# A change to a kernel

A Trainium2 kernel in raw Bass. Each change is traced through the code before it is run; then its result is given, and at the end why.

## The inputs

From the reference program:

~~~python
D_MODEL = 1024
BATCH = 1
SEQ = 256
DEPTH = 1
DEC_BATCH = 8
DEC_SEQ = 4
PAST_LEN = 2048
PAGE_SIZE = 128
D_MIX = D_MODEL
S5_WIDTH = D_MIX // 4
S5_GROUP = 16
S5_GROUPS = S5_WIDTH // S5_GROUP
S5_STATE = 64
RG_WIDTH = D_MIX // 4
RG_BLOCKS = 8
RG_BLOCK = RG_WIDTH // RG_BLOCKS
RG_CONV = 4
RG_C = 8.0
ML_WIDTH = D_MIX // 2
ML_HEADS = 4
ML_DK = ML_WIDTH // ML_HEADS
ML_DV = ML_WIDTH // ML_HEADS
ML_CHUNK = 64
N_EXPERTS = 32
TOP_K = 4
D_FF = D_MODEL
SWIGLU_LIMIT = 7.0
SWIGLU_ALPHA = 1.702
MOE_BLOCK = 128
EPS = 1e-5
IN_SIZES = (S5_WIDTH, RG_WIDTH, RG_WIDTH, ML_WIDTH, ML_WIDTH, ML_WIDTH, ML_WIDTH, ML_HEADS, ML_HEADS)
N_IN = sum(IN_SIZES)
IN_SPLITS = tuple(int(s) for s in np.cumsum(IN_SIZES)[:-1])
kernel_name = "hybrid_s5_rglru_mlstm_moe_step"
F32 = jnp.float32
~~~

The reference program's inputs, by name, type and shape:

~~~text
x_prompt: float32 [1, 256, 1024]
x_sample: float32 [8, 4, 1024]
state_s5_re: float32 [1, 8, 16, 64]
state_s5_im: float32 [1, 8, 16, 64]
state_rg_h: float32 [1, 8, 256]
state_rg_conv: float32 [1, 8, 3, 256]
state_ml_c: float32 [1, 8, 4, 128, 128]
state_ml_n: float32 [1, 8, 4, 128]
state_ml_m: float32 [1, 8, 4]
norm1_g: float32 [1, 1024]
w_in: float32 [1, 1024, 2824]
s5_lambda_re: float32 [1, 16, 64]
s5_lambda_im: float32 [1, 16, 64]
s5_log_step: float32 [1, 16]
s5_b_re: float32 [1, 16, 64, 16]
s5_b_im: float32 [1, 16, 64, 16]
s5_c_re: float32 [1, 16, 16, 64]
s5_c_im: float32 [1, 16, 16, 64]
s5_d: float32 [1, 256]
s5_glu_w: float32 [1, 256, 256]
s5_glu_b: float32 [1, 256]
rg_conv_w: float32 [1, 4, 256]
rg_conv_b: float32 [1, 256]
rg_wa: float32 [1, 8, 32, 32]
rg_ba: float32 [1, 256]
rg_wx: float32 [1, 8, 32, 32]
rg_bx: float32 [1, 256]
rg_lambda: float32 [1, 256]
ml_gate_bias: float32 [1, 8]
ml_norm_g: float32 [1, 512]
w_out: float32 [1, 1024, 1024]
norm2_g: float32 [1, 1024]
router_w: float32 [1, 1024, 32]
router_b: float32 [1, 32]
exp_w1: float32 [1, 32, 1024, 2048]
exp_b1: float32 [1, 32, 2048]
exp_w2: float32 [1, 32, 1024, 1024]
exp_b2: float32 [1, 32, 1024]
final_norm_g: float32 [1024]
~~~

## The kernel

This version passes the check below. Parts that the changes do not touch are left out, as marked.

~~~python
from contextlib import ExitStack
import math
import concourse.bass as bass
from concourse import mybir
ALU = mybir.AluOpType
ACT = mybir.ActivationFunctionType
AX = mybir.AxisListType
F32 = mybir.dt.float32
BF16 = mybir.dt.bfloat16
I32 = mybir.dt.int32
U32 = mybir.dt.uint32
D = 1024
KD = D // 128
TP, NB, NT = 256, 8, 4
TS = NB * NT
T = TP + TS
TILES = [(0, 128), (128, 128), (256, 32)]
# ... lines 18 to 21 left out
NE, TOPK, FF = 32, 4, 1024
NPAIR = NE // 2
# ... lines 24 to 27 left out
CH = 4096
# ... lines 29 to 37 left out
FILLS, _fills_of = {}, [0] * 8
# ... lines 39 to 41 left out
        FILLS[name] = (b, _fills_of[b])
# ... lines 43 to 56 left out
_place(["nT", "wo2", "wo10", "h2T0", "h2T1", "h2T4", "h2T5", "wo11", "lg", "cum02", "h2T2", "h2T3", "lg1", "cum1"],
# ... lines 58 to 94 left out
def build_program(nc, a, o):
    ctx = ExitStack()
    with ctx:
        def sb(name, shape, dt=F32):
            return ctx.enter_context(nc.sbuf_tensor(name, shape, dt))
# ... lines 100 to 108 left out
        iota_e = sb("iota_e", [128, NE])
# ... lines 110 to 114 left out
        psum = ctx.enter_context(nc.psum_tensor("psum", [128, 8, 512], F32))
        def carve(base, shape):
            region, at = base
            n = math.prod(shape[1:])
            v = region[0:shape[0], at:at + n]
            if len(shape) == 3:
                v = v.rearrange("p (x y) -> p x y", x=shape[1])
            if len(shape) == 4:
                v = v.rearrange("p (x y z) -> p x y z", x=shape[1], y=shape[2])
            base[1] += n
            assert base[1] <= region.shape[1], (shape, base[1])
            return v
        mx = ExitStack()
        def ms(name, shape, dt=F32):
            return mx.enter_context(nc.sbuf_tensor(name, shape, dt))
# ... lines 130 to 137 left out
        rb = [rgb[:], 0]
        xc, rr, ri, rt, gate = (carve(rb, [128, 2, T]) for _ in range(5))
        hT = ms("hT", [128, KD, T])
# ... lines 141 to 168 left out
        v_tok, v2 = carve(ra, [128, 2, H, 129]), carve(ra, [128, 129])
        E, E2 = carve(ra, [128, H, 384]), carve(ra, [128, TS])
        qm = carve(ra, [128, H, NB * (TS + NT)])
        assert ra[1] <= CH
        ra[1] = CH
        kw, k2 = carve(ra, [128, 2, H, 128]), carve(ra, [128, 128])
        stS, smpS, scS = carve(ra, [128, H, 384]), carve(ra, [128, TS]), carve(ra, [128, H, TS])
        rb = [ring_a[:], 6 * CH + 2 * H * NB - NB * 129]
        assert H * NB + 4 * CH + ra[1] <= rb[1]
        vw = carve(rb, [128, NB, 129])
        rb = [ra[0], H * 129 * 3]
        pt1, pt2 = carve(rb, [128, J5, 128]), carve(rb, [128, J5, 128])
        b_in = carve(rb, [128, 2, J5, C5])
        b_t = carve(rb, [128, 2, J5, C5])
        BB = carve(rb, [128, 2 * J5, 2, C5])
        c_in = carve(rb, [128, 4, P5])
        CBk = carve(rb, [128, 4, 2 * P5])
        vrow, srow, prow = carve(rb, [128, 128]), carve(rb, [128, 128]), carve(rb, [128, 128])
        nuS = qkT[:, 0:9 * 129].rearrange("p (i v) -> p i v", v=129)
        rb = [ring_a[:], 0]
        c0 = carve(rb, [128, H * NB, 129]).rearrange("p (h b) v -> p h b v", h=H)
        rb = [ring[:, 3, :], 0]
        w_ir, s_first_two = carve(rb, [128, 2, 2, T]), carve(rb, [128, 2, 2, T])
        wB, wax = carve(rb, [128, 4, 128]), carve(rb, [128, 2, 2, 128])
        decay_1, xpS, wgate = carve(rb, [128, T]), carve(rb, [128, 2, NB, 3 + NT]), carve(rb, [128, KD, 32])
        gate_parts, part_sums = t_dve[:], sm[:, 18, :]
        rb = [x1[:].rearrange("p i n -> p (i n)"), 0]
        o_tok, o2 = carve(rb, [128, 2, 512]), carve(rb, [128, 128])
        bias_in = carve(rb, [128, 768])
        bias_parts = carve(rb, [128, 3 * 384]).bitcast(BF16).rearrange("p (w n) -> p w n", w=3)
        rb[1] = 9 * 128
        products = carve(rb, [128, 2, T])
        squares = products[:, 0, 0:128]
        rb[1] = 9 * 128 + 768
        decays = [t_dve[:], decay_1] + [carve(rb, [128, T]) for _ in range(4)]
        rb = [xn[:].rearrange("p i n -> p (i n)"), 0]
        cP = carve(rb, [128, H, 129])
        rb[1] = 0
        s_next_two = carve(rb, [128, 2, 2, T])
        rb[1] = 3 * D - (T + 10 * 128)
        assert rb[1] >= 2 * 2 * T
        s_of = lambda j: (s_first_two if j % 4 < 2 else s_next_two)[:, j % 2]
        rows, rtok, stage = carve(rb, [128, T]), carve(rb, [128, 3, 128]), carve(rb, [128, 7, 128])
        mx.close()
        ring_b = sb("ring_b", [128, 2, CH])
# ... lines 214 to 220 stand in the diff
        g2b, gfb = sb("g2b", [128, D]), sb("gfb", [128, D])
        lg = sb("lg", [128, 3, NE])
        top = sb("top", [128, 3, 8])
        topi = sb("topi", [128, 3, 8], U32)
        topf = sb("topf", [128, 3, 8])
        gk = sb("gk", [128, 3, 8])
        gts = sb("gts", [128, 3, NE])
        mskb = sb("mskb", [128, 3, NE], BF16)
        slot = sb("slot", [128, NPAIR + 1, 3, 2])
        sgate = sb("sgate", [128, NPAIR + 1, 3, 2])
        selb = sb("selb", [128, 2, SLOTS], BF16)
        xg = sb("xg", [128, KD, 2, 128])
        aT = sb("aT", [128, 8, 128])
        sgt = sb("sgt", [128, T])
        S = sb("S", [128, 2, 3, 2, SLOTS])
# ... lines 236 to 241 stand in the diff
        g2_halves, row_halves = halves_of(g2b[:]), [halves_of(xn[:, i, :]) for i in range(3)]
        parts0 = (g2_halves[0], row_halves[2][0], row_halves[0][1])
        parts1 = (g2_halves[1], row_halves[2][1], row_halves[0][0])
        parted = yb[:].bitcast(BF16).rearrange("p x (y n) -> p (x y) n", y=2)
        aT_bf = aT[:].rearrange("p c n -> p (c n)").bitcast(BF16)
        second2 = aT_bf[:, 0:D]
        S_first = aT_bf[:, D:D + 2 * 3 * 2 * SLOTS].rearrange("p (u i x s) -> p u i x s", u=2, i=3, x=2)
        def half_of(v, h):
            return v[:, 512 * h:512 * h + 512]
        def by_chunk(v):
            return v.rearrange("p (k j s) -> p k s j", k=2, s=2)
        def chunks(part):
            return part.rearrange("p (k s j) -> p k s j", k=2, s=2)
        Sb = S[:].rearrange("p u i x s -> p (u i x s)").bitcast(BF16)[:, 0:2 * 3 * 2 * SLOTS].rearrange(
            "p (u i x s) -> p u i x s", u=2, i=3, x=2)
        sems = {}
        def sem(name):
            if name not in sems:
                sems[name] = ctx.enter_context(nc.semaphore(name))
            return sems[name]
# ... lines 262 to 270 left out
            assert counted[line] == VALUES[name][counted[name] - 1], (line, name)
            return sem(line)
        filled = [sem(f"filled{b}") for b in range(8)]
        drained = [sem(f"drained{b}") for b in range(8)]
        def bank(name):
            return psum[:, FILLS[name][0], :]
        def await_fill(eng, name):
            eng.wait_ge(filled[FILLS[name][0]], FILLS[name][1] + 1)
        def await_bank(pe, name):
            if FILLS[name][1]:
                pe.wait_ge(drained[FILLS[name][0]], FILLS[name][1])
        def ends_fill(ins, name):
            ins.then_inc(filled[FILLS[name][0]], 1)
        def vec(name, k=None):
            r, n = VEC[name]
            return vecs[:, r:r + n] if k is None else vecs[:, r + k:r + k + 1]
        ctx.enter_context(nc.allow_non_contiguous_dma(reason="a few rows of single values"))
        block = ctx.enter_context(nc.Block())
        def w_in_cols(c0_, n):
            return a["w_in"][0][:, c0_:c0_ + n].rearrange("(k p) n -> p k n", p=128)
        def slot_view(s, n):
            return ring[:, s, 0:KD * n].rearrange("p (k n) -> p k n", k=KD)
        WCH = [(U0, 512), (GR0, 512), (1024, 512), (1536, 512), (2048, 512), (2560, 256)]
        W1_STEPS, STEPS = KD, 12
        DEPTH = 8
        UNITS = [(0, 0), (1, 0), (0, 1), (1, 1), (2, None)]
        END_UNITS = [(0, 0), (0, 1), (1, 0), (1, 1), (2, None)]
        ADDED = (2, 4, 8)
        ADDS = 8
        SPARE = 4
        def step_slot(il, opening=False):
            s = il if opening and il < SPARE else (il - 1) % DEPTH
            return s, (ring[:, s, :] if s < 6 else ring_b[:, s - 6, :])
        def slot_filled(il, opening=False):
            s = step_slot(il, opening)[0]
            return sem(f"step_loaded{s}"), 16 if opening and il < SPARE else 16 * ((il - 1) // DEPTH) + 16
# ... lines 307 to 310 left out
        def load_vector(eng, name, src):
            r, n = VEC[name]
            eng.dma_start(vrow[r:r + n, :], src).then_inc(sem("vec_loaded"), 16)
        @block.sync
        def _(sp):
            def load_step(pair, il, narrow=False, end=False, opening=False):
                which = il % STEPS
                s, place = step_slot(il, opening)
                w1, x, kk = which < W1_STEPS, which % 2, which // 2
                if narrow:
                    place = place.rearrange("p (x n) -> p x n", x=2)
                    if w1:
                        src = a["exp_w1"][0][bass.ds(pair * 2, 2), 256 * kk:256 * kk + 256, :].rearrange("x (p s) n -> p x s n", s=2)[:, :, x]
                    else:
                        f0 = 512 * (kk - W1_STEPS // 2)
                        src = a["exp_w2"][0][bass.ds(pair * 2, 2), f0:f0 + 512, :].rearrange("x (p q s) n -> p x q (s n)", q=2, s=2)[:, :, x]
                elif w1:
                    src = a["exp_w1"][0][bass.ds(pair * 2 + x, 1), 256 * kk:256 * kk + 256, :].rearrange("x (p s) n -> p (x s n)", s=2)
                else:
                    f0 = 512 * (kk - W1_STEPS // 2)
                    src = a["exp_w2"][0][bass.ds(pair * 2 + x, 1), f0:f0 + 512, :].rearrange("x (p s) n -> p (x s n)", s=4)
                if end:
                    sp.dma_start(place[:, :, 0:1024], src[:, :, 0:1024]).then_inc(slot_filled(il)[0], 16)
                    sp.dma_start(place[:, :, 1024:2048], src[:, :, 1024:2048]).then_inc(sem("end_filled"), 16)
                else:
                    sp.dma_start(place, src).then_inc(slot_filled(il, opening)[0], 16)
            def load_spare():
                src = a["exp_w1"][0][0:2, 128 * SPARE:128 * SPARE + 256, :].rearrange("x (p s) n -> p x s n", s=2)[:, :, 0]
                sp.dma_start(acts[:, 0:2048], src[:, 0]).then_inc(sem("spare_loaded"), 16)
                sp.dma_start(acts[:, 2048:3072], src[:, 1, 0:1024]).then_inc(sem("spare_loaded"), 16)
                sp.dma_start(gfb[:], src[:, 1, 1024:2048]).then_inc(sem("spare_loaded"), 16)
            def load_w_out(c):
                sp.dma_start(slot_view(3 - c, 512), a["w_out"][0][:, c * 512:(c + 1) * 512].rearrange(
                    "(k p) n -> p k n", p=128)).then_inc(sem(f"w_out{c}"), 16)
            for i in range(2):
                sp.dma_start(xn[:, i, :], a["x_prompt"][0, 128 * i:128 * i + 128, :]).then_inc(sem(f"x_loaded{i}"), 16)
            sp.dma_start(xn[0:TS, 2, :], a["x_sample"].rearrange("b t n -> (b t) n")).then_inc(sem("x_loaded2"), 16)
            for name, src in VECTORS[4:]:
                load_vector(sp, name, src)
            for c in range(6):
                if c == 1:
                    for x, name in enumerate(("s5_b_re", "s5_b_im")):
                        for gg in range(2):
                            sp.dma_start(b_in[64 * gg:64 * gg + 64, x], a[name][0].rearrange("(j g) p c -> g p j c", g=2)[gg]).then_inc(sem("b_loaded"), 16)
                    for x, name in enumerate(("s5_c_re", "s5_c_im")):
                        for tt in range(2):
                            sp.dma_start(c_in[:, 2 * x + tt, :], a[name][0, 8 * tt:8 * tt + 8].rearrange("g c p -> (g c) p")).then_inc(sem("c_loaded"), 16)
                    for x, name in enumerate(("state_s5_re", "state_s5_im")):
# ... lines 359 to 389 left out
            load_step(0, 7, narrow=True, opening=True)
# ... lines 391 to 394 left out
            load_step(0, 1, narrow=True, opening=True)
# ... lines 396 to 400 left out
            sp.wait_ge(*at("y3_ready", H + 1))
            load_step(0, 8, narrow=True, opening=True)
            sp.wait_ge(*at("c_prompt", 2))
            sp.wait_ge(*at("c0_used", 1))
            sp.wait_ge(*at("vw_ready", 8))
            load_step(0, 5, narrow=True, opening=True)
            sp.wait_ge(sem("m_stored"), 32)
            sp.dma_start(g2b[:], spread(a["norm2_g"][0:1, :], 0, 128)).then_inc(sem("router_loaded"), 16)
            sp.dma_start(rw[:], a["router_w"][0].rearrange("(k p) e -> p k e", p=128)).then_inc(sem("router_loaded"), 16)
            sp.dma_start(rbias[:], spread(a["router_b"][0:1, :], 0, 128)).then_inc(sem("router_loaded"), 16)
            for h in range(H):
                b, f = FILLS[f"cu{h}2"]
                sp.wait_ge(filled[b], f + 1)
            load_step(0, 6, narrow=True, opening=True)
# ... lines 415 to 434 stand in the diff
                    sp.wait_ge(sem("step_done"), done + (il + 1 - DEPTH))
                    load_step(q * 2 + il // STEPS, il, narrow=(first and il < STEPS) or (last and il >= STEPS),
                              end=(last and il == 2 * STEPS - 1))
            with sp.Fori(1, NPAIR // 2 - 1) as q:
                load_pairs(q, q * (2 * STEPS))
            load_pairs(NPAIR // 2 - 1, (NPAIR // 2 - 1) * (2 * STEPS), last=True)
            sp.dma_start(gfb[:], spread(a["final_norm_g"].rearrange("(a n) -> a n", a=1), 0, 128)).then_inc(sem("gf_loaded"), 16)
            def store_rows(n):
                for i in range(2):
                    sp.wait_ge(sem("y_final"), n + i + 1)
                    sp.dma_start(o[0][0, 128 * i:128 * i + 128, :], y_out[:, i, :]).then_inc(sem("stored"), 16)
                sp.wait_ge(sem("y_final"), n + 3)
                sp.dma_start(o[1].rearrange("b t n -> (b t) n"), y_out[0:TS, 2, :]).then_inc(sem("stored"), 16)
            store_rows(0)
            with sp.If(most > SLOTS):
                with sp.Fori(1, SWEEPS) as r:
                    with sp.If(most > r * SLOTS):
# ... lines 452 to 454 left out
                        load_pairs(NPAIR // 2 - 1, r * (NPAIR * STEPS) + (NPAIR // 2 - 1) * (2 * STEPS), last=True)
# ... lines 456 to 459 left out
        def _(pool):
# ... lines 461 to 505 left out
            po(g.iota(iota_e[:], pattern=[[1, NE]], base=0, channel_multiplier=0, allow_small_or_imprecise_dtypes=True))
# ... lines 507 to 565 left out
        def _(act):
# ... lines 567 to 571 left out
            for name, src in VECTORS[:4]:
                load_vector(act, name, src)
# ... lines 574 to 695 left out
            act.sem_inc(drained[FILLS["rows"][0]], 1)
# ... lines 697 to 726 left out
            for i in range(2):
# ... lines 728 to 732 left out
                act.sem_inc(drained[FILLS[f"kt{i}"][0]], 1)
# ... lines 734 to 754 left out
            act.sem_inc(drained[FILLS["rgT"][0]], 1)
# ... lines 756 to 762 left out
            act.sem_inc(drained[FILLS["s5T"][0]], 1)
# ... lines 764 to 790 left out
            for x in range(2):
                src = stage[:, 5 + x, :]
                act.dma_start(o[2 + x][0, 0].rearrange("(j g) p -> j (g p)", g=2), src[0:J5, :]).then_inc(sem("stored"), 16)
                act.dma_start(o[9 + x][0].rearrange("b (j g) p -> (b j) (g p)", g=2), src[J5:9 * J5, :]).then_inc(sem("stored"), 16)
# ... lines 795 to 797 left out
            act.sem_inc(drained[FILLS["nT"][0]], 1)
            act.dma_start(o[14][0].rearrange("b h k -> (b h) k"), stage[0:32, 0, :]).then_inc(sem("stored"), 16)
            act.dma_start(o[7][0, 0], stage[32:36, 0, :]).then_inc(sem("stored"), 16)
            def mean_square(m, i):
                n = TILES[i][1]
                act.wait_ge(*at("x1_added", m + 1))
                A(gfb[0:n, :], x1[0:n, i, :], ACT.Square, accum_out=st2[0:n, i:i + 1]).then_inc(says_now("ms2_ready"), 1)
# ... lines 805 to 824 left out
            A(gk[:, :, 0:TOPK], gk[:, :, 0:TOPK], ACT.Exp).then_inc(says_now("top_exp"), 1)
            def gathered_first():
                for x in range(2):
                    act.wait_ge(sem("gather_ready"), x + 1)
                    A(xg[:, 2 * x:2 * x + 2], psum[:, 6 - 2 * x:8 - 2 * x, 0:256].rearrange("p k (u n) -> p k u n", u=2),
                      ACT.Copy).then_inc(sem("xg_copied"), 1)
            def gathered(t, part):
                for x in (0, 1) if part is None else (part,):
                    act.wait_ge(sem("gather_ready"), t * 4 + x + 1)
                    A(xg[:, 2 * x:2 * x + 2], psum[:, 6 + x % 2, :].rearrange("p (k u n) -> p k u n", k=2, u=2),
                      ACT.Copy).then_inc(sem("xg_copied"), 1)
            def pair_steps(gp, t, onward):
                def sigmoid(x):
                    act.wait_ge(sem("g_clipped"), gp * 2 + 1 + x)
                    A(sg1[:, x, :], gact[:, x, :], ACT.Sigmoid, scale=1.702).then_inc(sem("sig_ready"), 1)
                def turned(x):
                    act.wait_ge(sem("aT_ready"), gp * 2 + 1 + x)
                    A(aT[:, 4 * x:4 * x + 4, :], psum[:, x, :].rearrange("p (k n) -> p k n", k=4), ACT.Copy).then_inc(sem("aT_copied"), 1)
                def gates_turned():
                    act.wait_ge(sem("sgt_ready"), gp + 1)
                    A(sgt[:], psum[:, 2 if onward else 6, 0:T], ACT.Copy).then_inc(sem("sgt_copied"), 1)
# ... lines 846 to 860 left out
                A(yb[:, 0, :], psum[:, 4, :], ACT.Copy).then_inc(sem("y_copied"), 1)
                act.wait_ge(sem("step_done"), gp * STEPS + STEPS)
                A(yb[:, 1, :], psum[:, 5, :], ACT.Copy).then_inc(sem("y_copied"), 1)
            def two_pairs(t, last=False):
                pair_steps(t * 2, t, False)
                pair_steps(t * 2 + 1, t, not last)
            def part_of(dst, rows_):
                A(chunks(dst), by_chunk(rows_), ACT.Copy).then_inc(sem("part_made"), 1)
            def moved(dst, src):
                A(dst, src, ACT.Copy).then_inc(sem("part_made"), 1)
            def split_right():
                row0, row1, row2 = half_of(xn[:, 0, :], 1), half_of(xn[:, 1, :], 1), half_of(xn[0:TS, 2, :], 1)
                part_of(half_of(parts0[0], 1), row0)
                part_of(half_of(parts1[0], 1), row1)
                part_of(half_of(part2[0:TS, :], 1), row2)
# ... lines 876 to 880 left out
                part_of(half_of(second2[0:TS, :], 1), row2)
# ... lines 882 to 886 left out
                part_of(half_of(part2[2 * TS:3 * TS, :], 1), row2)
                act.wait_ge(sem("part_made"), 6)
                moved(half_of(part2[TS:2 * TS, :], 1), half_of(second2[0:TS, :], 1))
            def split_left():
                row0, row1, row2 = half_of(xn[:, 0, :], 0), half_of(xn[:, 1, :], 0), half_of(xn[0:TS, 2, :], 0)
                part_of(half_of(part2[0:TS, :], 0), row2)
                part_of(half_of(parts0[0], 0), row0)
                part_of(half_of(parts1[0], 0), row1)
                act.wait_ge(sem("rest_made"), 7)
                part_of(half_of(second2[0:TS, :], 0), row2)
                act.wait_ge(sem("rest_made"), 10)
                part_of(half_of(part2[2 * TS:3 * TS, :], 0), row2)
                act.wait_ge(sem("part_made"), 15)
                moved(half_of(part2[TS:2 * TS, :], 0), half_of(second2[0:TS, :], 0))
            def split_last():
                row0, row1 = half_of(xn[:, 0, :], 0), half_of(xn[:, 1, :], 0)
                act.wait_ge(sem("rest_made"), 8)
                part_of(half_of(parts0[1], 0), row0)
                act.wait_ge(sem("rest_made"), 9)
                part_of(half_of(parts1[1], 0), row1)
                moved(half_of(parts0[1], 1), parted[:, 0, :])
                moved(half_of(parts1[1], 1), parted[:, 1, :])
            def split_third():
                row0, row1 = half_of(xn[:, 0, :], 0), half_of(xn[:, 1, :], 0)
                act.wait_ge(sem("rest_made"), 11)
                part_of(half_of(parts0[2], 0), row0)
                moved(half_of(parts0[2], 1), parted[:, 2, :])
                act.wait_ge(sem("rest_made"), 12)
                act.wait_ge(sem("part_made"), 21)
                part_of(half_of(parts1[2], 0), row1)
                moved(half_of(parts1[2], 1), parted[:, 3, :])
                act.wait_ge(sem("part_made"), 24)
                act.sem_inc(sem("rows_split"), 1)
            def sweep(t0, opening=False):
                if opening:
# ... lines 922 to 934 left out
                two_pairs(t0 + (NPAIR // 2 - 1), last=True)
            act.wait_ge(*at("count_ready", 1))
            most = act.value_load(cnt[0:1, 0:1], min_val=0, max_val=T)
            def last_norm(n):
                A(st2[:, 14:15], st2[:, 12:13], ACT.Sqrt).then_inc(sem("table_reloaded"), 1)
                for i, (t0, rows_) in enumerate(TILES):
# ... lines 941 to 944 left out
                    A(psum[0:rows_, 4:6, :].rearrange("p b n -> p (b n)"), x1[0:rows_, i, :], ACT.Square,
# ... lines 946 to 949 left out
            sweep(0, opening=True)
# ... lines 951 to 957 left out
        def _(dve):
# ... lines 959 to 1102 left out
            log1p(g_log, g_exp, psum[:, 7, 0:14], g_t1, g_t2)
# ... lines 1104 to 1153 left out
            def s5_scan(j):
# ... lines 1155 to 1160 left out
                bu = psum[:, k:k + 2, 0:T]
# ... lines 1162 to 1174 left out
                dve.sem_inc(drained[k + 1], 1)
# ... lines 1176 to 1273 left out
            def weighted_half(i, c):
                n, cols = TILES[i][1], slice(512 * c, 512 * c + 512)
# ... lines 1276 to 1280 left out
                TT(xn[0:n, i, cols], x1[0:n, i, cols], g2b[0:n, cols], ALU.mult).then_inc(says_now("x2_ready"), 1)
# ... lines 1282 to 1288 left out
            chosen = chosen_.rearrange("p (i k e) -> p i k e", i=3, k=TOPK)
            weighted = yb[:].rearrange("p x n -> p (x n)")[:, 0:3 * TOPK * NE].rearrange("p (i k e) -> p i k e", i=3, k=TOPK)
            by_choice = lambda v, i: spread(v[:, i, 0:TOPK].unsqueeze(3), 3, NE)
            experts = lambda n: spread(spread(iota_e[:].unsqueeze(1).unsqueeze(1), 1, n), 2, TOPK)
# ... lines 1293 to 1317 left out
            src = lambda v: v.rearrange("p (q x) -> p q x", x=2)
            def slots(i, name):
                n = TILES[i][1]
                return TT(pairs(slot, i, n), src(bank(name)[0:n, NE * i:NE * i + NE] if i != 1 else bank(name)[:, 0:NE]), src(mskb[0:n, i, :]), ALU.mult)
            def added_half(i, c):
# ... lines 1323 to 1326 left out
                if c == 1:
                    dve.sem_inc(says_now("x1_added"), 1)
# ... lines 1329 to 1336 left out
            dve.sem_inc(says_now("x1_added"), 1)
# ... lines 1338 to 1344 left out
            dv(logits(0, bank("lg")[:, 0:NE]))
            drains(logits(2, bank("lg")[0:TS, 2 * NE:3 * NE]), "lg")
# ... lines 1347 to 1357 left out
            await_fill(dve, "lg1")
            drains(logits(1, bank("lg1")[:, 0:NE]), "lg1")
            best(1)
            says(choose(slice(1, 2), 1), "mask_ready", 2)
            says(TT(gk[:, :, 0:TOPK], top[:, :, 0:TOPK], spread(top[:, :, 0:1], 2, TOPK), ALU.subtract), "top_diff", 1)
            await_fill(dve, "cum1")
            dv(slots(1, "cum1"))
            drains(V.tensor_reduce(st2[:, 8:9], bank("cum1")[:, NE:2 * NE], AX.X, ALU.max), "cum1")
# ... lines 1366 to 1369 left out
            def add_combined(g0, banks, units=UNITS):
                for c, (i, nn) in enumerate(units):
                    dve.wait_ge(sem("combine_ready"), g0 * len(UNITS) + c + 1)
                    n = TILES[i][1]
                    if i < 2:
                        dst = x1[0:n, i, 512 * nn:512 * nn + 512]
                        TT(dst, dst, psum[0:n, banks[c], :], ALU.add).then_inc(sem("combine_added"), 1)
                    else:
                        for w in range(4):
                            dst = x1[0:n, i, 256 * w:256 * w + 256]
                            TT(dst, dst, psum[n * w:n * w + n, banks[c], 0:256], ALU.add).then_inc(sem("combine_added"), 1)
# ... lines 1381 to 1385 left out
            def split_rests():
                TT(S_first.rearrange("p u i x s -> p (u i) x s"),
                   spread(slot[:, 0:2, :, :].rearrange("p a i x -> p (a i) x").unsqueeze(3), 3, SLOTS), slots4, ALU.is_equal).then_inc(sem("s_again"), 1)
                row0, row1, row2 = half_of(xn[:, 0, :], 1), half_of(xn[:, 1, :], 1), half_of(xn[0:TS, 2, :], 1)
                dve.wait_ge(sem("part_made"), 1)
                rest_of(row0, half_of(parts0[0], 1))
                dve.wait_ge(sem("part_made"), 2)
                rest_of(row1, half_of(parts1[0], 1))
                dve.wait_ge(sem("part_made"), 3)
                rest_of(row2, half_of(part2[0:TS, :], 1))
# ... lines 1396 to 1400 left out
                rest_of(row2, half_of(second2[0:TS, :], 1))
                row0, row1, row2 = half_of(xn[:, 0, :], 0), half_of(xn[:, 1, :], 0), half_of(xn[0:TS, 2, :], 0)
                dve.wait_ge(sem("part_made"), 11)
                rest_of(row2, half_of(part2[0:TS, :], 0))
                dve.wait_ge(sem("part_made"), 12)
                rest_of(row0, half_of(parts0[0], 0))
                dve.wait_ge(sem("part_made"), 13)
                rest_of(row1, half_of(parts1[0], 0))
                dve.wait_ge(sem("part_made"), 14)
                rest_of(row2, half_of(second2[0:TS, :], 0))
                dve.wait_ge(sem("part_made"), 17)
                rest_of(row0, half_of(parts0[1], 0))
                dve.wait_ge(sem("part_made"), 18)
                rest_of(row1, half_of(parts1[1], 0))
            def pair_steps(q, gp, t, u, first=False, onward=False, last=False, opening=False):
# ... lines 1416 to 1423 left out
                TT(SG[:], S[:, u] if opening else Sb[:, u], wide(sgate, p), ALU.mult).then_inc(sem("sg_ready"), 1)
                if opening and u == 0:
# ... lines 1426 to 1432 left out
                for x in range(2):
                    dve.wait_ge(sem("w1_done"), gp * 3 + 2 * x + 1)
                    TSC(gact[:, x, :], psum[:, x, :], 7.0, None, ALU.min).then_inc(sem("g_clipped"), 1)
                    if x == 0:
                        dve.wait_ge(sem("w1_done"), gp * 3 + 2)
                    else:
                        dve.wait_ge(sem("step_done"), gp * STEPS + W1_STEPS)
                    dl(TSC(uact[:, x, :], psum[:, 2 + x, :], 7.0, -7.0, ALU.min, ALU.max))
                    dve.wait_ge(sem("g_clipped"), gp * 2 + 1 + x)
                    dl(STT(out=uact[:, x, :], in0=uact[:, x, :], scalar=1.0, in1=gact[:, x, :], op0=ALU.add, op1=ALU.mult))
                    dve.wait_ge(sem("sig_ready"), gp * 2 + 1 + x)
                    TT(gact[:, x, :], uact[:, x, :], sg1[:, x, :], ALU.mult).then_inc(sem("act_ready"), 1)
                if not last:
# ... lines 1446 to 1448 left out
            def two_pairs(q, t, first=False, last=False, opening=False):
                pair_steps(q, t * 2, t, 0, first=first, opening=opening)
                pair_steps(q, t * 2 + 1, t, 1, onward=not last, last=last, opening=opening)
            def sweep(t0, opening=False):
                two_pairs(0, t0, first=True, opening=opening)
                with dve.Fori(1, NPAIR // 2 - 1) as q:
                    two_pairs(q, t0 + q)
                two_pairs(NPAIR // 2 - 1, t0 + (NPAIR // 2 - 1), last=True)
                add_combined(t0 * 2 + (NPAIR - 1), END_BANKS, END_UNITS)
                dve.wait_ge(sem("combine_added"), (t0 * 2 + NPAIR) * ADDS)
                V.tensor_copy(st2[0:1, 13:14], x1[0:1, 0, 0:1]).then_inc(sem("swept"), 1)
            says(V.tensor_copy(cnt[:], st2[:, 8:9]), "count_ready", 1)
            dve.wait_ge(*at("top_exp", 1))
            dv(V.tensor_reduce(gk[:, :, 4:5], gk[:, :, 0:TOPK], AX.X, ALU.add))
# ... lines 1463 to 1469 stand in the diff
            for w in (1, 2):
                dv(V.tensor_copy(slot[TS * w:TS * w + TS, 0:NPAIR, 2, :], slot[0:TS, 0:NPAIR, 2, :]))
            dve.wait_ge(sem("s_ready"), 1)
            most = dve.value_load(cnt[0:1, 0:1], min_val=0, max_val=T)
            def last_rows(n):
                dve.wait_ge(sem("gf_loaded"), 16)
                for i, (t0, rows_) in enumerate(TILES):
                    dve.wait_ge(sem("root3_ready"), n + i + 1)
                    dv(V.reciprocal(st2[0:rows_, 4 + i:5 + i], st2[0:rows_, 4 + i:5 + i]))
                    STT(out=y_out[0:rows_, i, :], in0=x1[0:rows_, i, :], scalar=st2[0:rows_, 4 + i:5 + i], in1=gfb[0:rows_, :],
                        op0=ALU.mult, op1=ALU.mult).then_inc(sem("y_final"), 1)
            sweep(0, opening=True)
            last_rows(0)
            with dve.If(most > SLOTS):
# ... lines 1484 to 1493 left out
                dve.sem_inc(sem("sums_done"), 1)
                last_rows(3)
        @block.tensor
        def _(pe):
# ... lines 1498 to 1517 left out
            pe.sem_inc(says_now("xn_used"), 1)
# ... lines 1519 to 1521 left out
            def channels(name, c, col, between=None):
                await_bank(pe, name)
                w = slot_view(c % 3, WCH[c][1])
                for k in range(KD):
                    m = M(bank(name)[:, 0:T], w[:, k, col:col + 128], hT[:, k, :], start=(k == 0), stop=(k == KD - 1))
                    if k == KD - 1:
# ... lines 1528 to 1530 left out
            def tokens(name, c, col, i):
# ... lines 1532 to 1534 left out
                for k in range(KD):
                    m = M(bank(name)[:, 0:256], hT[:, k, t0:t0 + n], w[:, k, col:col + 256], start=(k == 0), stop=(k == KD - 1))
                ends_fill(m, name)
            def sample_tokens(name, halves):
                await_bank(pe, name)
                for k in range(KD):
                    for h in range(H):
                        c, col = halves[h // 2]
                        w = slot_view(c % 3, WCH[c][1])
                        m = M(bank(name)[TS * h:TS * h + TS, 0:128], hT[:, k, TP:T], w[:, k, col + 128 * (h % 2):col + 128 * (h % 2) + 128],
                              start=(k == 0), stop=(k == KD - 1))
                ends_fill(m, name)
            def used(name, count):
                b, f = FILLS[name]
                pe.wait_ge(filled[b], f + 1)
                pe.sem_inc(says_now("w_in_used"), 1)
# ... lines 1551 to 1557 left out
            def s5_out(q):
# ... lines 1559 to 1567 left out
                if q % 2 == 1:
                    pe.wait_ge(*at("s5_used", q + 1))
                    pe.sem_inc(filled[FILLS[f"ys{tt}"][0]], 1)
            def gate_products():
                await_bank(pe, "gp")
                for k in range(KD):
# ... lines 1574 to 1643 left out
            pe.sem_inc(says_now("cb_used"), 1)
# ... lines 1645 to 1648 left out
            def row_steps(k):
# ... lines 1650 to 1655 left out
                else:
                    for h in (2 * k - 12, 2 * k - 11):
                        m = M(rb_[:, 320 + TS * h:320 + TS * h + TS], sel4[:, h, :], gsm[0:H, 6, 0:TS], start=True, stop=True)
                    if k == KD - 1:
# ... lines 1660 to 1772 left out
            pe.sem_inc(says_now("c0_used"), 1)
# ... lines 1774 to 1795 left out
            def output(i, c, k, first=False, last=False):
# ... lines 1797 to 1800 left out
                m = M(bank(name)[0:n, :], mixT[:, k, t0:t0 + n], slot_view(3 - c, 512)[:, k, :], start=first, stop=last)
                if last:
# ... lines 1803 to 1812 left out
            pe.sem_inc(says_now("y_turned"), 1)
# ... lines 1814 to 1826 left out
            for m, (c, k) in enumerate([(c, k) for c in range(2) for k in range(2, KD)] + [(c, k) for c in range(2) for k in range(2)]):
# ... lines 1828 to 1834 left out
                output(0, c, k, first=(k == 2), last=(k == 1))
# ... lines 1836 to 1842 left out
            for k in range(KD):
                for c in range(4):
                    m = M(bank("wo2")[TS * c:TS * c + TS, 0:256], mixT[:, k, TP:T],
                          slot_view(3 - c // 2, 512)[:, k, 256 * (c % 2):256 * (c % 2) + 256], start=(k == 0), stop=(k == KD - 1))
# ... lines 1847 to 1856 left out
            def logits(i, hf):
                t0, n = TILES[i]
                b, f = FILLS[f"h2T{2 * i + hf}"]
                out = bank("lg1")[:, 0:NE] if i == 1 else bank("lg")[0:n, NE * i:NE * i + NE]
                pe.wait_ge(drained[b], f + 1)
                for k in range(4 * hf, 4 * hf + 4):
                    m = M(out, h2T[:, k, t0:t0 + n], rw[:, k, :], start=(k == 0), stop=(k == KD - 1))
                return m
            for k in range(KD):
                output(1, 0, k, first=(k == 0), last=(k == KD - 1))
            pe.wait_ge(filled[FILLS["wo10"][0]], FILLS["wo10"][1] + 1)
            pe.sem_inc(says_now("w_out_used"), 1)
# ... lines 1869 to 1871 left out
            for k in range(KD):
                output(1, 1, k, first=(k == 0), last=(k == KD - 1))
# ... lines 1874 to 1880 left out
                if k == 6:
                    pe.wait_ge(*at("mask_ready", 1))
                    await_bank(pe, "cum02")
                    M(cum[:, 0:NE], upper[:], mskb[:, 0, :], start=True, stop=True)
                    M(cum[0:TS, 2 * NE:3 * NE], ones_bf[:, 0:TS], mskb[:, 0, :], start=True, stop=False)
                    ends_fill(M(cum[0:TS, 2 * NE:3 * NE], upper[0:TS, 0:TS], mskb[0:TS, 2, :], start=False, stop=True), "cum02")
            pe.wait_ge(filled[FILLS["wo11"][0]], FILLS["wo11"][1] + 1)
            pe.sem_inc(says_now("w_out_used"), 1)
            turn_rows(1, (0,))
            def bias(bk, col):
                cols = bsplit[0:96].rearrange("p (q n) -> p q n", q=4)
                cols = cols[:, col // 512, 0:512] if col < 2 * FF else cols[:, (col - 2 * FF) // 256:(col - 2 * FF) // 256 + 2, 512:768]
                return M(psum[:, bk, :], selb[0:96].rearrange("p x s -> p (x s)"), cols, start=True, stop=False)
            def gather_first(c, tiles):
                for i in tiles:
                    n = TILES[i][1]
                    m = M(psum[:, (6, 7, 4, 5)[c], 0:256], xn[0:n, i, 256 * (c // 2) + c % 2:256 * (c // 2) + 256:2],
# ... lines 1898 to 1903 left out
            await_bank(pe, "lg1")
            logits(1, 0)
            ends_fill(logits(1, 1), "lg1")
# ... lines 1907 to 1911 left out
            M(cum[:, 0:NE], ones_bf[:], mskb[:, 0, :], start=True, stop=False)
            M(cum[:, 0:NE], ones_bf[0:TS, :], mskb[0:TS, 2, :], start=False, stop=False)
            M(cum[:, 0:NE], upper[:], mskb[:, 1, :], start=False, stop=True)
            for i, (t0, n) in enumerate(TILES):
                m = M(cum[:, NE:2 * NE], ones_bf[0:n, :], mskb[0:n, i, :], start=(i == 0), stop=(i == 2))
# ... lines 1917 to 1919 left out
            for bk in (0, 2, 3):
                bias(bk, 512 * bk)
# ... lines 1922 to 1927 left out
            def gather(part, halves=(0, 1)):
                pe.wait_ge(sem("rows_split"), 1)
                pieces = [(part_, 128, 0) for part_ in parts0] + [(part_, 128, 1) for part_ in parts1] + [(part2[:], 3 * TS, 2)]
                for c in range(4 * part + 2 * halves[0], 4 * part + 2 * halves[-1] + 2):
                    for x, (rows_, n, i) in enumerate(pieces):
                        m = M(psum[:, 6 + c // 2 % 2, 256 * (c % 2):256 * (c % 2) + 256], rows_[0:n, 128 * c:128 * c + 128],
# ... lines 1934 to 1936 left out
            def gather_opening(half):
                pe.wait_ge(sem("s_again"), 1)
                pe.wait_ge(sem("part_made"), 10)
                pieces = ((half_of(parts0[0], 1), 128, 0), (parted[:, 0, :], 128, 0), (parted[:, 2, :], 128, 0),
                          (half_of(parts1[0], 1), 128, 1), (parted[:, 1, :], 128, 1), (parted[:, 3, :], 128, 1),
                          (half_of(part2[:], 1), 3 * TS, 2))
                for c in (2 * half, 2 * half + 1):
                    for x, (rows_, n, i) in enumerate(pieces):
                        m = M(psum[:, 6 + half, 256 * (c % 2):256 * (c % 2) + 256], rows_[0:n, 128 * c:128 * c + 128],
                              S_first[0:n, :, i].rearrange("p u x s -> p u (x s)"), start=(x == 0), stop=(x == len(pieces) - 1))
                m.then_inc(sem("gather_ready"), 1)
            def combine(c, bk, units=UNITS):
                i, nn = units[c]
                t0, n = TILES[i]
                if i < 2:
                    m = M(psum[0:n, bk, :], sgt[:, t0:t0 + n], yb[:, nn, :], start=True, stop=True)
                else:
                    for w in range(4):
                        m = M(psum[n * w:n * w + n, bk, 0:256], sgt[:, t0:t0 + n], yb[:, w // 2, 256 * (w % 2):256 * (w % 2) + 256],
                              start=True, stop=True)
                m.then_inc(sem("combine_ready"), 1)
            def pair_steps(gp, t, u, first=False, onward=False, last=False, opening=False):
                narrow = last or (first and u == 0)
                in_spare = opening and u == 0
                def await_step(w):
                    il = STEPS * u + w
                    filled_slot, value = slot_filled(il, in_spare)
                    pe.wait_ge(filled_slot, t * 48 + value)
                    return step_slot(il, in_spare)[1]
                def both(w):
                    if narrow:
                        place = await_step(w)
                        return [place[:, 2048 * x:2048 * x + 2048] for x in range(2)]
                    if w % 2 == 0:
                        await_step(w)
                        await_step(w + 1)
                    il = STEPS * u + w - w % 2
                    return [step_slot(il + x)[1][:, 2048 * (w % 2):2048 * (w % 2) + 2048] for x in range(2)]
                def step_ends(m, w):
                    if narrow:
                        m.then_inc(sem("step_done"), 1)
# ... lines 1978 to 2009 stand in the diff
                            m.then_inc(sem("w1_done"), 1)
                def w2_step(j):
                    w = both(W1_STEPS + j)
                    ending = last and j == 3
                    for s, nn in ((0, 0), (0, 1), (1, 0), (1, 1)) if j < 3 or ending else ((0, 0), (1, 0), (0, 1), (1, 1)):
                        if ending and (s, nn) == (1, 0):
                            pe.wait_ge(sem("end_filled"), t * 2 + (16 - 2 * (NPAIR // 2 - 1)))
                        for x in range(2):
                            m = M(psum[64 * x:64 * x + 64, 4 + nn, :], aT[:, 2 * j + s, 64 * x:64 * x + 64],
                                  w[x][:, 1024 * s + 512 * nn:1024 * s + 512 * nn + 512], start=False, stop=(j == 3 and s == 1))
                        if j == 3 and (s, nn) == (1, 0):
                            m.then_inc(sem("y0_done"), 1)
                    step_ends(m, W1_STEPS + j)
                def turn_activations(x):
                    pe.wait_ge(sem("act_ready"), gp * 2 + 1 + x)
                    for c in range(4):
                        m = TR(psum[:, x, 128 * c:128 * c + 128], gact[:, x, c:512:4], ident[:])
                    m.then_inc(sem("aT_ready"), 1)
                def turn_gates(bk):
                    pe.wait_ge(sem("sg_ready"), gp + 1)
                    for i, (t0, n) in enumerate(TILES):
                        m = TR(psum[:, bk, t0:t0 + n], SG[0:n, i].rearrange("p x s -> p (x s)"), ident[0:n, 0:n])
                    m.then_inc(sem("sgt_ready"), 1)
                combining = not (first and u == 0)
                if not opening:
                    pe.wait_ge(sem("selb_ready"), gp + 1)
                    for bk in range(4):
# ... lines 2037 to 2044 stand in the diff
                    if combining and k < 3:
                        for c in (2 * k, 2 * k + 1) if k < 2 else (4,):
                            if c < 2:
                                pe.wait_ge(sem("y_copied"), gp * 2 - 1)
                            else:
                                if c == 2:
                                    pe.wait_ge(sem("y_copied"), gp * 2)
                                pe.wait_ge(sem("combine_added"), (gp - 1) * ADDS + c - 1)
                            combine(c, 6 + c % 2)
                    if not combining and k in ((2, 3) if opening else (1, 3)):
                        pe.wait_ge(sem("xg_copied"), t * 4 + 2)
                        if opening:
                            gather_opening(k - 2)
                        else:
# ... lines 2059 to 2084 left out
            def two_pairs(t, first=False, last=False, opening=False):
                pair_steps(t * 2, t, 0, first=first, opening=opening)
                pair_steps(t * 2 + 1, t, 1, onward=not last, last=last)
            def sweep(t0, opening=False):
                if not opening:
                    pe.wait_ge(sem("s_ready"), t0 + 1)
                    gather(0)
                two_pairs(t0, first=True, opening=opening)
                with pe.Fori(1, NPAIR // 2 - 1) as q:
                    two_pairs(t0 + q)
                two_pairs(t0 + (NPAIR // 2 - 1), last=True)
# ... lines 2096 to 2100 left out
            sweep(0, opening=True)
# ... lines 2102 to 2129 left out
~~~

## The check

Each version is built for the chip and then run in the instruction-level simulator with its race detector on. The run must end, and the outputs must be finite and agree with the reference within bounds. A version can fail by a data race, a semaphore race, a deadlock, NaN or inf, wrong values, a read of memory that it has not written, or a refusal by the build. The simulator fills memory that was never written with NaN and refuses most reads of bytes that still belong to an earlier tile.

## Change 1, to the kernel above

~~~diff
--- before.py
+++ after.py
@@ -214,7 +214,6 @@
         acts = sb("acts", [128, 3 * 1024])
         rb = [acts[:], 0]
         h2T, rw, rbias = carve(rb, [128, KD, T]), carve(rb, [128, KD, NE]), carve(rb, [128, NE])
-        chosen_ = carve(rb, [128, 3 * TOPK * NE])
         y_out = acts[:].rearrange("p (i n) -> p i n", i=3)
         rb = [acts[:], 0]
         gact, sg1, uact = (carve(rb, [128, 2, 512]) for _ in range(3))
@@ -236,6 +235,7 @@
         SG = sb("SG", [128, 3, 2, SLOTS])
         yb = sb("yb", [128, 2, 512])
         part2 = sb("part2", [128, D], BF16)
+        chosen_ = yb[:].rearrange("p x n -> p (x n)")[:, 3 * TOPK * NE:6 * TOPK * NE]
         def halves_of(tile_):
             v = tile_.bitcast(BF16)
             return v[:, 0:D], v[:, D:2 * D]
@@ -415,20 +415,21 @@
             for h in range(H):
                 sp.wait_ge(*at("c_new", h + 1))
                 sp.dma_start(o[13][0, :, h].rearrange("b k v -> k b v"), c0[:, h, :, 0:128]).then_inc(sem("c_stored"), 16)
-            sp.wait_ge(sem("c_stored"), 64)
-            load_step(0, 0, narrow=True, opening=True)
             stored = 16 * 10
             sp.wait_ge(*at("w_out_used", 1))
             load_step(0, 3, narrow=True, opening=True)
+            sp.wait_ge(sem("c_stored"), 64)
+            load_step(0, 0, narrow=True, opening=True)
             sp.wait_ge(*at("w_out_used", 2))
             load_step(0, 2, narrow=True, opening=True)
             sp.wait_ge(*at("ms2_ready", 3))
+            b, f = FILLS["lg1"]
+            sp.wait_ge(drained[b], f + 1)
+            load_spare()
             sp.wait_ge(*at("count_ready", 1))
             most = sp.value_load(cnt[0:1, 0:1], min_val=0, max_val=T)
-            sp.wait_ge(sem("chosen_used"), 1)
-            load_spare()
             for il in range(DEPTH + 1, 2 * STEPS):
-                sp.wait_ge(sem("step_done"), il - DEPTH if il < DEPTH + 1 + SPARE else il + 1 - DEPTH)
+                sp.wait_ge(sem("step_done"), il - DEPTH if il < DEPTH + KD - 1 else il + 1 - DEPTH)
                 load_step(il // STEPS, il, narrow=(il < STEPS))
             def load_pairs(q, done, first=False, last=False):
                 for il in range(2 * STEPS):
@@ -1463,7 +1464,6 @@
             dv(V.reciprocal(gk[:, :, 4:5], gk[:, :, 4:5]))
             dv(TT(gk[:, :, 0:TOPK], gk[:, :, 0:TOPK], spread(gk[:, :, 4:5], 2, TOPK), ALU.mult))
             dv(TT(weighted, chosen, by_choice(gk, slice(0, 3)), ALU.mult))
-            dve.sem_inc(sem("chosen_used"), 1)
             dv(V.tensor_reduce(gts[:], weighted.rearrange("p i k e -> p i e k"), AX.X, ALU.add))
             for i, (t0, n) in enumerate(TILES):
                 dv(V.tensor_copy(pairs(sgate, i, n), src(gts[0:n, i, :])))
@@ -1978,32 +1978,32 @@
                     elif w % 2:
                         m.then_inc(sem("step_done"), 2)
                 def w1_step(k):
-                    if u == 0 and k % 2 == 0:
+                    if u == 0 and (k % 2 == 0 or in_spare and k == SPARE + 1):
                         pe.wait_ge(sem("xg_copied"), t * 4 + k // 2 + 1)
-                    if in_spare and k == SPARE:
-                        pe.wait_ge(sem("spare_loaded"), 48)
-                        w = [acts[:, 0:2048], acts[:, 2048:3072]]
-                    else:
-                        w = both(k)
+                    w = both(k)
                     for bk in (0, 2, 1, 3):
                         for x in range(2):
-                            if in_spare and k == SPARE and x == 1 and bk >= 2:
-                                cols = gfb[:, 512 * bk - 1024:512 * bk - 512]
-                            else:
-                                cols = w[x][:, 512 * bk:512 * bk + 512]
-                            m = M(psum[64 * x:64 * x + 64, bk, :], xg[:, k, u, 64 * x:64 * x + 64], cols, start=False, stop=(k == KD - 1))
+                            m = M(psum[64 * x:64 * x + 64, bk, :], xg[:, k, u, 64 * x:64 * x + 64],
+                                  w[x][:, 512 * bk:512 * bk + 512], start=False, stop=(k == KD - 1))
                         if k == KD - 1 and bk != 3:
                             m.then_inc(sem("w1_done"), 1)
                     step_ends(m, k)
+                def spare_cols(x, bk):
+                    at_ = 2048 * x + 512 * bk
+                    return acts[:, at_:at_ + 512] if at_ < 3072 else gfb[:, at_ - 3072:at_ - 2560]
                 def last_w1_steps():
                     if u == 0:
                         pe.wait_ge(sem("xg_copied"), t * 4 + 4)
-                    w = {k: both(k) for k in (KD - 2, KD - 1)}
+                    ks = (SPARE if in_spare else KD - 2, KD - 1)
+                    if in_spare:
+                        pe.wait_ge(sem("spare_loaded"), 48)
+                    w = {k: both(k) for k in ks if not (in_spare and k == SPARE)}
                     for bk in (0, 2, 1, 3):
-                        for k in (KD - 2, KD - 1):
+                        for k in ks:
                             for x in range(2):
+                                cols = w[k][x][:, 512 * bk:512 * bk + 512] if k in w else spare_cols(x, bk)
                                 m = M(psum[64 * x:64 * x + 64, bk, :], xg[:, k, u, 64 * x:64 * x + 64],
-                                      w[k][x][:, 512 * bk:512 * bk + 512], start=False, stop=(k == KD - 1))
+                                      cols, start=False, stop=(k == KD - 1))
                             if bk == 3:
                                 step_ends(m, k)
                         if bk != 3:
@@ -2037,8 +2037,10 @@
                         if bk == 2 and combining:
                             pe.wait_ge(sem("sgt_copied"), gp)
                         bias(bk, 512 * bk)
-                for k in range(KD if last else KD - 1):
-                    if k == KD - 2 and not last:
+                last_steps = KD - 1
+                w1_order = (0, 1, 2, 3, 5, 6, last_steps) if in_spare else range(KD if last else KD - 1)
+                for k in w1_order:
+                    if (k == last_steps if in_spare else k == KD - 2 and not last):
                         last_w1_steps()
                     else:
                         w1_step(k)
~~~

### Trace

1. Hunks in order.
 - `chosen_` leaves the carve of `acts` (columns 2592:2976).
 - `chosen_` becomes `yb` columns 384:768.
 - SP: `load_step(0, 0, ...)` with its `c_stored` wait moves behind `load_step(0, 3, ...)`. `load_spare()` moves ahead of `count_ready`, behind `ms2_ready` 3 and `drained` of "lg1". The `chosen_used` wait goes. The refill threshold changes from `DEPTH + 1 + SPARE` = 13 to `DEPTH + KD - 1` = 15.
 - DVE: the `chosen_used` increment goes.
 - PE: step 4 of the opening pair leaves `w1_step` and joins step 7 in `last_w1_steps`, reading `acts` and `gfb` through `spare_cols`.
 - PE: the opening order becomes 0, 1, 2, 3, 5, 6, then the last call.

2. Does the new `chosen_` fit and stay alone? `yb` is 2*512 = 1024 columns. `weighted` takes 0:384 and `chosen_` takes 384:768, so the two are disjoint. `parted` also views `yb`: each of its four rows is 256 fp32 columns, so `parted[:, 1]` and `parted[:, 2]` overlap `chosen_`. The last reader of `chosen` is `TT(weighted, chosen, by_choice(...))` on DVE. The writers of `parted` and the call of `split_rests` are left out. `weighted` already overlaps `parted[:, 0]` and `parted[:, 1]` and is read one instruction later than `chosen`, so whatever orders that reduce before `parted[:, 1]` covers part of this too. `parted[:, 2]` is a further remainder and is handled later than `parted[:, 0]`. The printed lines show no fault. What else held these bytes before `mx.close()` is not printed.

3. Does the earlier `load_spare()` overwrite live data? It writes `acts` 0:3072 and all of `gfb`. `acts` held `h2T` (8*288 = 2304), `rw` (256, to 2560) and `rbias` (32, to 2592). The last readers on PE are `logits(1, 0)` and `logits(1, 1)`, which end fill "lg1". DVE waits for that fill and then runs `drains(logits(1, bank("lg1")[:, 0:NE]), "lg1")`, the last logits call, which increments `drained`. SP waits for f + 1. The Trainium skill says matmuls complete in program order, so the "lg" products are finished as well. `gfb` was the discard output of `mean_square`, and `ms2_ready` 3 covers all three tiles. Those bytes are free.

4. Does the removed `chosen_used` pair leave a waiter? Its one printed wait and its one printed increment both go. Its purpose was `chosen_` inside `acts`, which no longer holds.

5. Can the new SP order block? `load_step(0, 0)` now follows `w_out_used` 1, which comes from PE's output projection. That projection reads `w_out` slots and not step 0. `c_stored` 64 is still waited for before slot 0 is overwritten. No cycle appears.

6. Refill counts, with `step_done` rising by 1 per narrow step. The opening order gives completions 1 to 8 for steps 0, 1, 2, 3, 5, 6, 4, 7.
 - il = 9 refills slot 0 and waits 1: step 0 finished.
 - il = 12 refills slot 3 and waits 4: step 3 finished.
 - il = 13 refills slot (13-1)%8 = 4, which holds step 5, and waits 5: step 5 is the fifth.
 - il = 14 refills slot 5, holding step 6, and waits 6.
 - il = 15 refills slot 6, holding step 7, and waits 15+1-8 = 8.
 - il = 16 refills slot 7, holding step 8, and waits 9.
 The new threshold 15 agrees with the new order.

7. `xg_copied` waits: k = 0 waits 1, k = 2 waits 2, k = 5 waits 5//2+1 = 3 (the added `k == SPARE + 1` clause), k = 6 waits 4, and the last call waits 4. Steps 4 and 5 both use `xg` rows 4:6, copied by the third. The accumulation still ends with k = 7, and `stop` matches it. Hooks on k within the left-out lines cannot be checked.

8. Does the spare data survive until its last read? `gact, sg1, uact` are carved from `acts` in that order: `gact` 0:1024, `sg1` 1024:2048, `uact` 2048:3072. Formerly step 4 ran wholly before step 7, so no `w1_done` of the pair fired before the spare had been read. Now banks run as 0, 2, 1, 3, each doing k = 4 then k = 7, and `w1_done` follows each of the first three.
 Reads by bank from `at_ = 2048 * x + 512 * bk`:
 - bank 0: `acts` 0:512 and 2048:2560.
 - bank 2: `acts` 1024:1536 and `gfb` 0:512.
 - bank 1: `acts` 512:1024 and 2560:3072.
 - bank 3: `acts` 1536:2048 and `gfb` 512:1024.

9. DVE writers, gp = 0. `gact[:, 0]` is 0:512, after `w1_done` 1 (bank 0 finished): safe. `uact[:, 0]` is 2048:2560, after `w1_done` 2: bank 0 read it already, safe. `gact[:, 1]` is 512:1024, after `w1_done` 3 (bank 1 finished): safe. `uact[:, 1]` is 2560:3072, after `step_done` 8: safe. The layout suits `gact` and `uact`.

10. The ACT writer is `sigmoid(x)`: `act.wait_ge(sem("g_clipped"), gp * 2 + 1 + x)` followed by `A(sg1[:, x, :], gact[:, x, :], ACT.Sigmoid, ...)`. For x = 0 the wait is `g_clipped` 1, raised by the DVE clip that needed only `w1_done` 1, so only bank 0 is known to be finished. The write goes to `acts` 1024:1536, exactly what PE reads as the spare columns for bank 2, x = 0. The chain PE bank 0 → DVE → ACT says nothing of PE's bank 2 matmul, which is issued after the one that raised `w1_done` 1. `w1_done` 2 is waited for by DVE only after it has raised `g_clipped` 1.

11. The same for x = 1: `g_clipped` 2 follows `w1_done` 3, i.e. bank 1 finished. `sg1[:, 1]` is 1536:2048, the spare columns of bank 3, x = 0, which PE reads after raising `w1_done` 3. By the printed waits alone, this may be a second unordered pair. Could other waits close it? The calls of `sigmoid` stand in left-out lines (846 to 860), so an unseen earlier ACT wait on a later PE event cannot be excluded. The printed waits of `sigmoid` itself give no such order. PE likely reads first in time, since a clip and a semaphore hop precede the activation, but the Trainium skill states that engines run in parallel and unsynchronised access to one memory is a hazard.

12. Weighing: counts, refills and the early load close. The certain finding is the write of `sg1` over spare columns that PE still has to read, for bank 2. The race detector should report it in the first pair of the opening sweep, before any wrong value matters. The forecast is a data race between ACT's write and PE's read of `acts`.

Verdict before the run: it fails with a data race (chance of passing: 9 in 100).

### Result

The version failed with a data race.

~~~text
RaceCondition: Single-core race (core 0)
WRITE(acts) without proper synchronization with prior op READ(acts) which is PE instruction #698, but this WRITE is only synchronized with PE instructions through #697.
Prior Instruction I-4736 :  PE Matmult out=[dt.float32@psum_set+1024:[[4096, 64], [1, 512]]] in=[dt.float32@acts_set+1024:[[3072, 128], [1, 512]], dt.float32@xg_set+1024:[[2048, 128], [1, 64]]] start_tensor_calc=False stop_tensor_calc=False tile_size=(128, 64) tile_position=(0, 0) 
Current Instruction I-1703 : ACT Activation wait:S[g_clipped]>=R[Activation_tmp_1700] out=[dt.float32@acts_set+1024:[[3072, 128], [1, 512]]] in=[dt.float32@acts_set:[[3072, 128], [1, 512]], 0, 1.702, 0] func=ActivationFunctionType.Sigmoid  update:S[sig_ready]++1
~~~

## Trying a fix

Steps 10 and 11 found it: I-1703 is `sigmoid(0)` writing `sg1[:, 0]`, `acts` 1024:1536. I-4736, PE #698, reads those columns for bank 2, x = 0; `g_clipped` carries order only through #697, bank 0's last matmul. The layout puts `sg1` where banks 2 and 3 read.

~~~diff
--- before.py
+++ after.py
@@ -217,5 +217,5 @@
         y_out = acts[:].rearrange("p (i n) -> p i n", i=3)
         rb = [acts[:], 0]
-        gact, sg1, uact = (carve(rb, [128, 2, 512]) for _ in range(3))
+        gact, uact, sg1 = (carve(rb, [128, 2, 512]) for _ in range(3))
         g2b, gfb = sb("g2b", [128, D]), sb("gfb", [128, D])
         lg = sb("lg", [128, 3, NE])
~~~

`sg1[:, 0]` becomes 2048:2560, read by bank 0 before `w1_done` 1; `sg1[:, 1]` becomes 2560:3072, read by bank 1 before `w1_done` 3. `uact` takes 1024:2048, written after `w1_done` 2 and `step_done` 8, when banks 2 and 3 are finished. The total stays 3072 columns and no count changes. The risks are a left-out line that relies on the old places, and a hook on k = 4 that the opening order now skips. Chance of passing: 82 in 100.

The patched version passed the check.

The pass confirms that the new order of carving removes the reported race, and no further fault showed, so neither risk named in the forecast did harm in the simulator; the patched version was not run on a chip. The patch cures the fault by layout: no wait or count is added, and neither an overlap nor a part of the change is given up. One line covers both halves of `sg1`.

## Why change 1 failed

The deciding rule, from code and message, is that a write must be ordered after every earlier read of its bytes. The Trainium skill's architecture page calls unsynchronised access by two engines a real hazard.

Before the change, step 4 read all spare columns in `w1_step(4)`, before `last_w1_steps` raised any `w1_done` of the pair.

On a chip the overwrite is possible, but PE issues that read next while ACT follows a DVE hop, so damage is unclear; not run.

The trace in hindsight. The trace's forecast was right, by the real cause: step 10, resting on the address list in step 8, names exactly the reported pair. Step 11's doubt that an unseen ACT wait might order the pair is settled for x = 0 by the message. Its second pair, `sg1[:, 1]` against bank 3's read of 1536:2048, is not named there; in the patched version those columns belong to `uact[:, 1]`, which DVE writes only after `step_done` 8. Step 2's statement that `parted[:, 2]` "is handled later than `parted[:, 0]`" rested on left-out lines. The patched version leaves `chosen_`, the place of the early load and the refill counts of steps 2 to 6 as they were, so the check met no fault there.

To carry over. When a read of borrowed columns moves into a loop that signals after each bank, list for every signal which columns have been read and compare them with what each engine behind that signal writes next, including engines reached through another.
